# A change to a kernel

A Trainium2 kernel in Tile for eight cores. Each change is traced through the code before it is run; then its result is given, and at the end why.

## The inputs

From the reference program:

~~~python
D_MODEL = 1024
BATCH = 1
SEQ = 512
DEPTH = 1
HEAD_DIM = 64
FOX_HEADS = 8
MOBA_HEADS = 8
FOX_WIDTH = FOX_HEADS * HEAD_DIM
MOBA_WIDTH = MOBA_HEADS * HEAD_DIM
ROPE_DIM = HEAD_DIM // 4
ROPE_THETA = 500000.0
FOX_Q_BLOCK = 128
FOX_FORGET_BIAS = 2.0
MOBA_BLOCK = 256
MOBA_TOPK = 3
MOBA_Q_CHUNK = 32
RMS_EPS = 1e-6
IN_SPLITS = (FOX_WIDTH, FOX_WIDTH, FOX_WIDTH, FOX_WIDTH,
             MOBA_WIDTH, MOBA_WIDTH, MOBA_WIDTH, MOBA_WIDTH,
             D_MODEL, D_MODEL, FOX_HEADS)
IN_WIDTH = 4 * FOX_WIDTH + 4 * MOBA_WIDTH + 2 * D_MODEL + FOX_HEADS
kernel_name = "fox_moba_gated_hybrid"
_drawn_inputs = setup_float32
def setup_float32(seed: int = 0) -> dict:
    key = jax.random.key(0)
    ks = jax.random.split(key, 12)
    f32 = jnp.float32
    x = jax.random.normal(ks[0], (BATCH, SEQ, D_MODEL), f32)
    norm_g = 1.0 + 0.02 * jax.random.normal(ks[1], (DEPTH, D_MODEL), f32)
    w_in = jax.random.normal(ks[2], (DEPTH, D_MODEL, IN_WIDTH), f32) * D_MODEL ** -0.5
    b_f = FOX_FORGET_BIAS + 0.1 * jax.random.normal(ks[3], (DEPTH, FOX_HEADS), f32)
    b_gate = 0.02 * jax.random.normal(ks[4], (DEPTH, 2, D_MODEL), f32)
    fox_q_g = 1.0 + 0.02 * jax.random.normal(ks[5], (DEPTH, HEAD_DIM), f32)
    fox_k_g = 1.0 + 0.02 * jax.random.normal(ks[6], (DEPTH, HEAD_DIM), f32)
    moba_q_g = 1.0 + 0.02 * jax.random.normal(ks[7], (DEPTH, HEAD_DIM), f32)
    moba_k_g = 1.0 + 0.02 * jax.random.normal(ks[8], (DEPTH, HEAD_DIM), f32)
    w_fox = jax.random.normal(ks[9], (DEPTH, FOX_WIDTH, D_MODEL), f32) * FOX_WIDTH ** -0.5
    w_moba = jax.random.normal(ks[10], (DEPTH, MOBA_WIDTH, D_MODEL), f32) * MOBA_WIDTH ** -0.5
    w_out = jax.random.normal(ks[11], (DEPTH, D_MODEL, D_MODEL), f32) * D_MODEL ** -0.5
    return {"x": x, "norm_g": norm_g, "w_in": w_in, "b_f": b_f, "b_gate": b_gate,
            "fox_q_g": fox_q_g, "fox_k_g": fox_k_g, "moba_q_g": moba_q_g,
            "moba_k_g": moba_k_g, "w_fox": w_fox, "w_moba": w_moba, "w_out": w_out}
def setup_float32(seed=0):
    import zlib
    import numpy as np
    out = dict(_drawn_inputs(seed))
    spreads = {}
    factors = {'norm_g': 8.0,
     'b_f': 6.431,
     'b_gate': 8.0,
     'fox_q_g': 8.0,
     'fox_k_g': 8.0,
     'moba_q_g': 8.0,
     'moba_k_g': 8.0}
    for name, (base, spread) in spreads.items():
        noise = np.random.default_rng([zlib.crc32(name.encode()), seed]).standard_normal(out[name].shape)
        drawn = base * np.exp(spread * noise) if base else spread * noise
        out[name] = __import__('jax').numpy.asarray(drawn.astype(out[name].dtype))
    for name, factor in factors.items():
        out[name] = (out[name] * factor).astype(out[name].dtype)
    return out
def setup_inputs():
    return {k: jnp.asarray(v).astype(jnp.bfloat16) for k, v in setup_float32(0).items()}
~~~

## The kernel

This version passes the check below. Parts that the changes do not touch are left out, as marked.

~~~python
import numpy as np
import ml_dtypes
import concourse.bass as bass
import concourse.tile as tile
from concourse import mybir
from concourse.replica_groups import get_cc_xor_peer_info
ACT = mybir.ActivationFunctionType
ALU = mybir.AluOpType
AX = mybir.AxisListType
BF = mybir.dt.bfloat16
F32 = mybir.dt.float32
F32R = mybir.dt.float32r
GROUPS = [list(range(8))]
EPS = 1e-6
NEG = -1e30
def input_shard_spec():
    return {"b_gate": (None, "core_a", None)}
def _tables():
    half = 8
    inv = 500000.0 ** (-np.arange(half, dtype=np.float64) * 2.0 / 16)
# ... lines 21 to 24 left out
    T = np.concatenate([c16, s16, c16, s16], 0).astype(np.float32)
    P = np.zeros((2, 128, 128), np.float32)
    S = np.zeros((2, 128, 128), np.float32)
    for w in range(2):
        for j in range(16):
            P[w, 64 + j, 32 * w + j] = 1.0
            if j < 8:
                P[w, 64 + j + 8, 32 * w + 16 + j] = -1.0
            else:
                P[w, 64 + j - 8, 32 * w + 16 + j] = 1.0
            S[w, 32 * w + j, 64 + j] = 1.0
            S[w, 32 * w + 16 + j, 64 + j] = 1.0
    D = np.eye(128, dtype=np.float32)
    D[64:80] = 0
    blk = np.zeros((128, 128), np.float32)
    blk[:64, :64] = 1
    blk[64:, 64:] = 1
    mask = np.where(np.arange(128)[None, :] <= np.arange(128)[:, None], 0.0, NEG)
# ... lines 43 to 60 stand in the diff
            o["uses"].add(alloc[1])
        for u in o["uses"]:
            if not alloc or alloc[1] != u:
                o["deps"] += [p["name"] for p in self.ops if p["alloc"] and p["alloc"][1] == u]
        self.ops.append(o)
        self.by[name] = o
    def issue(self, order, alt):
        for name in order.split():
            o = self.by[name]
            NM = NC[0].get_next_instruction_name()
            (o["alt"][2] if name in alt.split() else o["fn"])()
            print("PLANOP", name, NM, NC[0].get_next_instruction_name())
def kernel(tc: tile.TileContext, ins: dict, outs: list) -> None:
    nc = tc.nc
    NC.append(nc)
    out = outs[0]
    x = ins["x"]
    w = ins["w_in"][0]
# ... lines 79 to 81 left out
    with (
        tc.sbuf_pool(name="cst", bufs=1) as cst,
        tc.sbuf_pool(name="big", bufs=1) as big,
        tc.sbuf_pool(name="wk", bufs=2) as wk,
        tc.psum_pool(name="psa", bufs=3) as psa,
        tc.psum_pool(name="psb", bufs=2) as psb,
        tc.psum_pool(name="psc", bufs=2) as psc,
        tc.psum_pool(name="psy", bufs=1) as psy,
    ):
        def mm_tile(dt=F32):
            return psc.tile([128, 512], dt, name="mm", tag="mm")
        def a_tile(name):
            return psa.tile([128, 512], F32, name=name, tag="a")
        def b_tile(name, shape=(128, 512), dt=F32):
            return psb.tile(list(shape), dt, name=name, tag="b")
        xs = big.tile([128, 4, 1024], BF, name="xs")
        xv = x[0].rearrange("(t p) d -> p t d", p=128)
        for t in range(3):
            nc.sync.dma_start(out=xs[:, t, :], in_=xv[:, t, :])
        pid = nc.sync.partition_id()
        wv4 = w[:, 0:4096].rearrange("(k p) (a b c) -> b p k a c", p=128, a=2, b=4)
        wqk = big.tile([128, 2, 8, 2, 64], BF, name="wqk")
        for b in range(2):
            for a in range(2):
                nc.sync.dma_start(out=wqk[:, b, :, a, :], in_=wv4[b][:, :, a, bass.ds(pid * 64, 64)])
            if b == 0:
                nc.sync.dma_start(out=xs[:, 3, :], in_=xv[:, 3, :])
        cm = cst.tile([128, 7, 128], BF, name="cm")
# ... lines 110 to 124 left out
        for hb in range(2):
            nc.sync.dma_start(
                out=wg[:, hb],
                in_=w[:, bass.ds(goff + (4096 + hb * 512), 128)].rearrange("(k p) c -> p k c", p=128),
            )
        wfm = big.tile([128, 8, 1024], BF, name="wfm")
        for half in range(2):
            cs = slice(half * 512, half * 512 + 512)
            nc.sync.dma_start(out=wfm[0:64, :, cs], in_=ins["w_fox"][0].rearrange("(h p) c -> p h c", p=64)[:, :, cs])
            nc.sync.dma_start(out=wfm[64:128, :, cs],
                              in_=ins["w_moba"][0].rearrange("(h p) c -> p h c", p=64)[:, :, cs])
        xres = big.tile([128, 512], BF, name="xres")
        for hc in range(2):
            nc.sync.dma_start(out=xres[hc * 64:hc * 64 + 64, :],
                              in_=x[0, bass.ds(pid * 64, 64), hc * 512:hc * 512 + 512])
        wo = big.tile([128, 8, 1024], BF, name="wo")
        wov = ins["w_out"][0].rearrange("(k p) c -> p k c", p=128)
        for half in range(2):
            nc.sync.dma_start(out=wo[:, half * 4:half * 4 + 4, :], in_=wov[:, half * 4:half * 4 + 4, :])
        ones = cst.tile([128, 128], BF, name="ones")
        nc.vector.memset(ones[:], 1.0)
        wide = cst.tile([128, 512], BF, name="wide")
        nc.gpsimd.memset(wide[:], 1.0)
        grow = cst.tile([8, 128], BF, name="grow")
        nc.scalar.dma_start(out=grow[:], in_=ins["norm_g"][0].rearrange("(k p) -> k p", p=128))
        ident = cst.tile([128, 128], BF, name="ident")
        nc.gpsimd.affine_select(out=ident[:], in_=ones[:], pattern=[[-1, 128]], compare_op=ALU.is_equal,
                                fill=0.0, base=0, channel_multiplier=1)
        nc.scalar.preload_act_table_set("natural_log_exp_and_others")
        hrow = cst.tile([2, 128], BF, name="hrow")
        for i, nm in enumerate(("q", "k")):
            nc.gpsimd.dma_start(out=hrow[i:1 + i, 0:64], in_=ins[f"fox_{nm}_g"][0:1, :])
            nc.gpsimd.dma_start(out=hrow[i:1 + i, 64:128], in_=ins[f"moba_{nm}_g"][0:1, :])
        gpid = nc.gpsimd.partition_id()
        brow = cst.tile([2, 128], BF, name="brow")
        for hb in range(2):
            nc.gpsimd.dma_start(
                out=brow[hb:1 + hb, :],
                in_=ins["b_gate"][0, 0:1, bass.ds((gpid % 4) * 128 + hb * 512, 128)],
            )
        bfb = cst.tile([128, 1], BF, name="bfb")
        nc.gpsimd.dma_start(out=bfb[:], in_=ins["b_f"][0:1, bass.ds(gpid, 1)].to_broadcast([128, 1]))
        blk = cm[:, 5, :]
        mask = cm[:, 6, :]
        epsb = cst.tile([128, 1], F32, name="epsb")
        nc.vector.memset(epsb[:], EPS)
        identr = cst.tile([128, 128], F32R, name="identr")
        hT32 = big.tile([128, 8, 512], F32R, name="hT32")
        hT16 = big.tile([128, 8, 512], BF, name="hT16")
        ss = cst.tile([128, 4], F32, name="ss")
        junk = big.tile([128, 1024], BF, name="junk")
# ... lines 176 to 182 stand in the diff
        ET = mybir.EngineType
        order = tc.manual_schedule(engines={ET.PE, ET.Activation, ET.DVE, ET.Pool})
        order.__enter__()
        ya = psy.tile([128, 4, 128], F32, name="ya")
        def warm(n):
            for _ in range(n):
                nc.tensor.matmul(ya[:].rearrange("p a b -> p (a b)"), lhsT=ones[:], rhs=wide[:], start=True, stop=True)
# ... lines 190 to 256 stand in the diff
        qk0 = [big_(f"qk0_{i}", (128, 512), F32R) for i in range(2)]
# ... lines 258 to 283 stand in the diff
        halves = [slice(0, 256), slice(256, 512)]
        for j in range(2):
            def mm_k(j=j):
                tl[f"p1{j}"] = b_tile("p1")
# ... lines 288 to 309 stand in the diff
                tl[f"R{i}"] = a_tile("R")
                nc.tensor.matmul(tl[f"R{i}"][:], lhsT=pd[:, 0, i, :], rhs=qk0[i][:], start=True, stop=True)
            def mm_pq(i=i):
                tl[f"pq{i}"] = a_tile("pq")
                nc.tensor.matmul(tl[f"pq{i}"][:], lhsT=pd[:, 1, i, :], rhs=qk0[i][:], start=True, stop=False)
# ... lines 315 to 333 stand in the diff
        for t2 in range(2):
            for j in range(2):
                t = 2 * t2 + j
                def mm_v(t2=t2, j=j, t=t):
                    if j == 0:
                        tl[f"v{t2}"] = b_tile("v", (128, 2, 256))
# ... lines 340 to 352 stand in the diff
            out=fl[:], in0=fl[:], scalar1=bff[:]))
        plan.op("fb", "DVE", .07, ["fa"], lambda: nc.vector.tensor_scalar_mul(out=au[:], in0=fl[:], scalar1=-1.0))
        plan.op("fc", "DVE", .07, ["fb"], lambda: nc.vector.tensor_tensor(out=au[:], in0=fl[:], in1=au[:], op=ALU.min))
        plan.op("fd", "ACT", .1, ["fc"], lambda: nc.scalar.activation(au[:], au[:], ACT.Exp))
        plan.op("fe", "ACT", .1, ["fd"], lambda: nc.scalar.activation(au[:], au[:], ACT.Ln, bias=1.0))
        plan.op("ff", "DVE", .07, ["fe"], lambda: nc.vector.scalar_tensor_tensor(
            out=nlf[:], in0=fl[:], scalar=0.0, in1=au[:], op0=ALU.min, op1=ALU.subtract))
        plan.op("lfb", "DVE", .34, ["ff"], lambda: nc.vector.tensor_scalar(
            out=lfb[:], in0=nlf[:].unsqueeze(2).to_broadcast([128, 4, 128]), scalar1=-1.0, scalar2=None, op0=ALU.mult))
        def mm_c():
            tl["cp"] = mm_tile()
            for t in range(4):
                nc.tensor.matmul(tl["cp"][:, t * 128:512], lhsT=lfb[:, t, :], rhs=tri[:, 0:512 - t * 128],
# ... lines 366 to 392 stand in the diff
                    if c == 0:
# ... lines 394 to 400 stand in the diff
                out=us[n][:], in0=tl[n][:], in1=rb[:], op=ALU.mult), uses=[n])
            nb = 0.0 if n == "z" else nbg[:, int(n[1]):int(n[1]) + 1]
            plan.op(f"{n}e", "ACT", .6, [f"{n}u", "nbg", "tbl"], lambda n=n, nb=nb: nc.scalar.activation(
                es[n][:], us[n][:], ACT.Tanh, scale=0.5, bias=nb))
            if n != "z":
                o_ = G[:, :, int(n[1]), :]
                i_ = es[n][:].rearrange("p (a b) -> p a b", a=8)
                plan.op(f"{n}s", "Pool", 1.45, [f"{n}e"], lambda o_=o_, i_=i_: nc.gpsimd.tensor_scalar(
# ... lines 409 to 418 stand in the diff
        for qt in range(4):
            n = (qt + 1) * 128
            for h in range(2):
                c = f"{qt}{h}"
                hs = slice(64 * h, 64 * h + 64)
                def mm_S(qt=qt, h=h, n=n, hs=hs, c=c):
                    s_ = tl["S" + c] = a_tile("s")
                    a_, b_ = (qT[hs], kT[hs]) if h else (QF, KF)
                    nc.tensor.matmul(s_[:, 0:n], lhsT=a_[:, qt * 128:n], rhs=b_[:, 0:n], start=True, stop=False)
                    nc.tensor.matmul(s_[:, qt * 128:n], lhsT=ident[:], rhs=mask, start=False, stop=True)
                m, l, pe_, ps, dg = (big.tile([128, w_], d, name=f"{nm}{c}") for nm, w_, d in (
                    ("m", 1, F32), ("l", 1, F32), ("pe", 512, BF), ("ps", 512, BF), ("dg", 128, BF)))
                def mm_T(qt=qt, c=c, pe_=pe_, dg=dg):
                    pt = tl["T" + c] = b_tile("pt")
                    for kt in range(qt + 1):
                        ks = slice(kt * 128, kt * 128 + 128)
# ... lines 435 to 441 stand in the diff
                        nc.scalar.activation(pe_[:, 0:n], tl["S" + c][:, 0:n], ACT.Exp, bias=m[:], accum_out=l[:]),
                        uses=["S" + c])
                plan.op("l" + c, "DVE", .08, ["e" + c], lambda l=l: nc.vector.reciprocal(l[:], l[:]))
                plan.op("d" + c, "DVE", .17, ["l" + c], lambda l=l, dg=dg: nc.vector.tensor_scalar(
                    out=dg[:], in0=ident[:], scalar1=l[:], scalar2=None, op0=ALU.mult),
                    alt=("ACT", .22, lambda l=l, dg=dg: nc.scalar.activation(dg[:], ident[:], ACT.Copy, scale=l[:])))
                plan.op("T" + c, "PE", .11 + .066 * (qt + 1), ["d" + c], mm_T, alloc=("b", "T" + c))
                plan.op("E" + c, "DVE", .065 + w1, ["T" + c], lambda c=c, n=n, ps=ps: nc.vector.tensor_copy(
                    out=ps[:, 0:n], in_=tl["T" + c][:, 0:n]), uses=["T" + c],
                    alt=("ACT", .05 + n / 1200, lambda c=c, n=n, ps=ps: nc.scalar.activation(
                        ps[:, 0:n], tl["T" + c][:, 0:n], ACT.Copy)))
                pst[qt, h] = ps
            def mm_V(qt=qt):
                for kt in range(qt + 1):
                    for h in range(2):
                        hs = slice(64 * h, 64 * h + 64)
                        nc.tensor.matmul(ya[hs, qt, :], lhsT=vs[:, kt, hs],
                                         rhs=pst[qt, h][:, kt * 128:(kt + 1) * 128], start=kt == 0, stop=kt == qt)
            plan.op(f"V{qt}", "PE", .11 + .066 * (qt + 1), [f"E{qt}0", f"E{qt}1"] + ["vs0", "vs1"][:1 + qt // 2], mm_V)
            def send(qt=qt):
                for arm in tc.SwitchCoreId([ET.Pool], n=128):
                    rk = arm.logical % 8
                    for dst in (2 * qt, 2 * qt + 1):
                        if dst != rk:
                            p = peer_of(arm, dst ^ rk)
                            cc.remote_dma(Yr[:, rk, :], Y[:, qt, dst % 2 * 64:dst % 2 * 64 + 64], remote_sem=sy,
                                          local_sem=sl, pid=p.peer_pid, routing_id=p.peer_routing_id,
                                          dma_engine_mask=p.peer_dma_mask)
                    if rk // 2 == qt:
                        nc.gpsimd.tensor_copy(out=Yr[:, rk, :], in_=Y[:, qt, rk % 2 * 64:rk % 2 * 64 + 64])
            plan.op(f"Y{qt}", "DVE", .2, [f"V{qt}", "gz"], lambda qt=qt: nc.vector.scalar_tensor_tensor(
                out=Y[:, qt, :], in0=ya[:, qt, :], scalar=0.5, in1=gz[:, qt * 128:qt * 128 + 128],
                op0=ALU.mult, op1=ALU.mult))
            plan.op(f"X{qt}", "Pool", .25, [f"Y{qt}"], send, tail=.3)
        def send_g():
# ... lines 477 to 483 stand in the diff
                cc.wait_inc(sy, tot, acquire=[Yr[:]])
            cc.wait_inc(sg, tl["ginc"], acquire=[Gr[:]])
            ops = [mm_tile() for _ in range(2)]
            tord = tc.manual_schedule(engines={ET.PE, ET.DVE, ET.Activation})
            tord.__enter__()
            for j in range(2):
# ... lines 490 to 518 stand in the diff
                else:
# ... lines 520 to 528 stand in the diff
            tord.__exit__(None, None, None)
            for j in range(2):
                for arm in tc.SwitchCoreId([ET.Pool], n=128):
                    if arm.logical % 8 == 0:
                        tot = sum(get_cc_xor_peer_info(arm.logical ^ s, s, node_id_4=0).peer_dma_mask.bit_count()
                                  for s in range(1, 8))
                        cc.wait_inc((so0, so1)[j], tot, acquire=[gbuf[:, j, :, :]])
        with tc.collective(replica_groups=GROUPS, shared_outs=[Gr[:], Yr[:], gbuf[:]], sems=6) as cc:
            sg, sy, sl, slb, so0, so1 = cc.sems
            plan.issue(ORDER, ALT)
            order.__exit__(None, None, None)
            tail()
            for arm in tc.SwitchCoreId([ET.Pool], n=128):
                rk = arm.logical % 8
                bits = [peer_of(arm, x).peer_dma_mask.bit_count() for x in range(8)]
                tot = sum(bits[1:]) + (2 * bits[rk] if rk else 0)
                cc.wait_inc(sl, tot, acquire_for_writing=[Y[:], osb[:]], block_collective=True)
# ... lines 546 to 552 stand in the diff
~~~

## The check

Each version is built for the chip and then run in the instruction-level simulator with its race detector on. The run must end, and the outputs must be finite and agree with the reference within bounds. A version can fail by a data race, a semaphore race, a deadlock, NaN or inf, wrong values, a read of memory that it has not written, or a refusal by the build. The simulator fills memory that was never written with NaN and refuses most reads of bytes that still belong to an earlier tile. Tile gives a tile its slot at its first write; tiles of one tag take their slots in the order in which the code first writes them, while other ready work may be reordered; a deadlock over slots is found when the kernel is built.

## Change 1, to the kernel above

~~~diff
--- before.py
+++ after.py
@@ -43,18 +43,20 @@
     C = np.concatenate([P[0], P[1], D, S[0], S[1], blk, mask.astype(np.float32)], 1)
     return T, C.astype(ml_dtypes.bfloat16)
 ORDER = """
-q rbc bff me0 qk0_0 bp k0 nbg sq0 v0 qk0_10 v1 sq10 R0 vs0 v2 U0 v3 fl0 blk0 vs1 k1 ln0 fl1 fa fb ex0 fc me1
-qk0_11 fd rbp fe sq11 ff R1 lfb rb blk1 U1 pq1 ln1 pq0 sel0 ex1 sel1 f0 cp tbl f1 QF zp0 S01 KF chi S31 m01 zp1
-m31 e01 zp2 clo e31 S21 zp3 l01 m21 S10 l31 S30 zu e21 g1p0 m30 d31 g1p1 ze d01 l21 T31 m10 e30 T01 d21 S00 gz
-g1p2 E01 e10 m00 g1p3 l30 E31 e00 S20 S11 d30 g0p0 m20 l00 T21 l10 g1u e20 T30 g0p1 E21 d10 E30 l20 g0p2 d00 g1e
-m11 T00 d20 g0p3 e11 E00 g1s T20 T10 l11 g0u E20 V3 E10 V0 d11 V2 g0e T11 Y0 Y2 E11 Y3 X0 g0s X2 V1 X3 Y1 XG X1
+onesr Ta0 ss0 gp Tb0 gx Tb1 ss1 Ha0 Ta1 Hb0 W1 Hb1 Ha1 gbuf Tb2 hp c00 Ta2 Hb2 W2 c01 Ha2 ss2 Ta3 tri gains Tb3
+qa Ha3 QF1 Hb3 c10 c11 ss3 bp q nbg pd10 h3 sel k0 pd11 sq0 pd00 me bff pd01 lnv Dm h2 k1 qk0_10 qk0_0 r sq10
+me0 Dr h1 qk0_11 blk0 pq0 R0 me1 ln0 U0 R1 sq11 v2 ex0 U1 blk1 h0 sel0 v3 f0 ln1 rbp vs1 v0 QF rb fl1 v1 ex1 pq1
+vs0 sel1 fl0 zp0 fa f1 zp1 fb fc KF S21 fd zp2 m21 fe tbl zp3 ff lfb S01 S11 zu cp e21 m01 m11 g1p0 e01 l21 g1p1
+chi d21 l01 d01 e11 S31 clo g1p2 ze l11 m31 T21 S30 gz E21 d11 S20 m30 e31 g0p0 g0p1 m20 e30 l31 g0p2 e20 S00
+l30 T11 d30 d31 S10 m00 E11 T30 e00 m10 g1p3 E30 l20 l00 d20 T31 e10 g1u T20 E31 g0p3 l10 E20 d10 V3 g1e g0u T10
+V2 d00 E10 g1s T01 g0e Y3 T00 Y2 E01 E00 g0s V1 V0 X2 Y1 XG X3 Y0 X1 X0
 """
-ALT = "g0s g1s gz E01 d10 E10 E11 E20 E30 d31 "
+ALT = "Hb0 h0 h1 Hb2 h2 c00 c01 Dm g0s gz d00 E00 E01 d10 E21 E30 d31 E31"
 NC = []
 class Plan:
     def __init__(self):
         self.ops, self.by = [], {}
-    def op(self, name, eng, dur, deps, fn, alloc=None, uses=(), rel=0.0, tail=0.0, alt=None):
+    def op(self, name, eng, dur, deps, fn=None, alloc=None, uses=(), rel=0.0, tail=0.0, alt=None):
         o = dict(name=name, eng=eng, dur=dur, deps=list(deps), fn=fn, alloc=alloc, uses=set(uses), rel=rel, tail=tail,
                  alt=alt)
         if alloc:
@@ -176,7 +178,7 @@
         Gr = big.tile([128, 8, 128], BF, name="Gr")
         Y = big.tile([128, 4, 128], BF, name="Y")
         Yr = big.tile([128, 8, 64], BF, name="Yr")
-        mT = big.tile([128, 8, 64], BF, name="mT")
+        mT = big.tile([128, 4, 128], BF, name="mT")
         osb = big.tile([128, 2, 256], BF, name="osb")
         gbuf = big.tile([128, 2, 8, 256], BF, name="gbuf")
         wqk32 = big.tile([128, 2, 8, 128], F32R, name="wqk32")
@@ -190,67 +192,8 @@
         bff = cst.tile([128, 1], F32, name="bff")
         nc.vector.tensor_copy(out=identr[:], in_=ident[:])
         gx = cst.tile([128, 8], F32, name="gx")
-        def cast_w(eng, i):
-            for a in range(2):
-                o, iw = wqk32[:, i, :, a * 64:a * 64 + 64], wqk[:, i, :, a, :]
-                if eng is nc.scalar:
-                    nc.scalar.activation(o, iw, ACT.Copy)
-                else:
-                    eng.tensor_copy(out=o, in_=iw)
         for _ in range(22):
             nc.tensor.matmul(ya[:, 0, :], lhsT=ones[:], rhs=ones[:], start=True, stop=True)
-        for t in range(4):
-            ts = slice(t * 128, t * 128 + 128)
-            if t == 3:
-                tps = [psa.tile([128, 5, 128], BF, name="tp3", tag="a") for _ in range(2)]
-            else:
-                tp = b_tile("tp", (128, 8, 128), BF)
-            for k in range(8):
-                dstk = tp[:, k, :] if t < 3 else tps[k // 5][:, k % 5, :]
-                nc.tensor.transpose(dstk, xs[:, t, k * 128:(k + 1) * 128], ident[:])
-                if t == 0 and k == 3:
-                    gp = psc.tile([128, 8], BF, name="gp", tag="mm")
-                    nc.tensor.transpose(gp[:], grow[:], ident[0:8, 0:8])
-                    nc.vector.tensor_copy(out=gx[:], in_=gp[:])
-            warm((0, 3, 3, 0)[t])
-            gxb = gx[:].unsqueeze(2)
-            if t < 3:
-                nc.vector.tensor_tensor(out=hT32[:, :, ts], in0=tp[:], in1=gxb.to_broadcast([128, 8, 128]), op=ALU.mult)
-                nc.scalar.activation(junk[:], xs[:, t, :], ACT.Square, accum_out=ss[:, t:t + 1])
-            else:
-                nc.vector.tensor_tensor(out=hT32[:, 0:5, ts], in0=tps[0][:],
-                                        in1=gxb[:, 0:5].to_broadcast([128, 5, 128]), op=ALU.mult)
-                for k in range(5, 8):
-                    nc.scalar.activation(hT32[:, k, ts], tps[1][:, k - 5, :], ACT.Copy, scale=gx[:, k:k + 1])
-                nc.scalar.activation(junk[:], xs[:, t, :], ACT.Square, accum_out=ss[:, t:t + 1])
-            if t == 1:
-                cast_w(nc.gpsimd, 0)
-            nc.gpsimd.tensor_copy(out=hT16[:, :, ts], in_=hT32[:, :, ts])
-        hp = psc.tile([128, 2], BF, name="hp", tag="mm")
-        nc.tensor.transpose(hp[:], hrow[:], ident[0:2, 0:2])
-        warm(4)
-        gains = cst.tile([128, 2], F32, name="gains")
-        nc.vector.tensor_copy(out=gains[:], in_=hp[:])
-        pd = cst.tile([128, 2, 2, 128], F32R, name="pd")
-        for i in range(2):
-            nc.vector.tensor_scalar_mul(out=pd[:, 0, i, :], in0=cm[:, i, :], scalar1=gains[:, i:1 + i])
-            nc.vector.tensor_scalar_mul(out=pd[:, 1, i, :], in0=cm[:, 2, :], scalar1=gains[:, i:1 + i])
-        tri = cst.tile([128, 512], F32R, name="tri")
-        nc.gpsimd.affine_select(out=tri[:], in_=ones[:, 0:1].to_broadcast([128, 512]), pattern=[[1, 512]],
-                                compare_op=ALU.is_ge, fill=0.0, base=0, channel_multiplier=-1)
-        QF, KF = [big.tile([128, 512], F32R, name=f"{nm}F") for nm in "QK"]
-        nc.gpsimd.memset(QF[64:128, :].bitcast(F32), 1.0 / 32)
-        nc.gpsimd.memset(gbuf[:].rearrange("p a b c -> p (a b c)").bitcast(F32), 0.0)
-        sel = cst.tile([64, 2, 128], F32R, name="sel")
-        nc.vector.tensor_copy(out=sel[:], in_=cm[0:64, 3:5, :])
-        cast_w(nc.scalar, 1)
-        lnv = cst.tile([128, 4], F32, name="lnv")
-        nc.scalar.activation(lnv[:], ss[:], ACT.Ln, scale=1.0 / 1024, bias=epsb[:])
-        r = cst.tile([128, 4], F32, name="r")
-        nc.scalar.activation(r[:], lnv[:], ACT.Exp, scale=-0.5)
-        mebc = cst.tile([128, 4, 128], F32R, name="mebc")
-        nc.vector.tensor_scalar(out=mebc[:], in0=ss[:].unsqueeze(2).to_broadcast([128, 4, 128]), scalar1=EPS / 16,
-                                scalar2=64 * EPS * EPS, op0=ALU.mult, op1=ALU.add)
         plan = Plan()
         tl = {}
         big_ = lambda nm, shape, dt: big.tile(list(shape), dt, name=nm)
@@ -258,26 +201,97 @@
         sqs = [big_(f"sqs_{i}", (128, 512), BF) for i in range(2)]
         rq = [big_(f"rq{i}", (128, 512), F32) for i in range(2)]
         Us = [big_(f"U{i}", (64, 512), F32R) for i in range(2)]
-        qT, kT = [big_(f"qkT{i}", (128, 512), F32R) for i in range(2)]
+        qT, kT, QF, KF = [big_(nm, (128, 512), F32R) for nm in ("qT", "kT", "QF", "KF")]
         vs = big_("vs", (128, 4, 128), BF)
-        fl = cst.tile([128, 4], F32, name="fl")
-        au = cst.tile([128, 4], F32, name="au")
-        nlf = cst.tile([128, 4], F32, name="nlf")
-        lfb = cst.tile([128, 4, 128], F32R, name="lfb")
-        rbc = cst.tile([128, 4, 128], F32R, name="rbc")
+        fl, au, nlf, me, lnv, r = [cst.tile([128, 4], F32, name=nm) for nm in ("fl", "au", "nlf", "me", "lnv", "r")]
+        lfb, Dm, Dr = [big_(nm, (128, 4, 128), F32R) for nm in ("lfb", "Dm", "Dr")]
         rb = cst.tile([128, 512], F32, name="rb")
-        nbg = cst.tile([128, 2], F32, name="nbg")
+        nbg, gains = [cst.tile([128, 2], F32, name=nm) for nm in ("nbg", "gains")]
         us = {n: big_(f"u_{n}", (128, 512), F32) for n in ("z", "g0", "g1")}
         es = {n: big_(f"e_{n}", (128, 512), F32) for n in ("z", "g0", "g1")}
         gz = big_("gz", (128, 512), F32)
         G = big.tile([128, 8, 2, 64], BF, name="G")
-        def A(o, i, f, **kw):
-            return lambda: nc.scalar.activation(o(), i(), f, **kw)
-        def mm_q():
-            tl["p0"] = a_tile("p0")
-            for k in range(8):
-                nc.tensor.matmul(tl["p0"][:], lhsT=wqk32[:, 0, k, :], rhs=hT32[:, k, :], start=k == 0, stop=k == 7)
-        plan.op("q", "PE", 2.1, [], mm_q, alloc=("a", "p0"))
+        pd = cst.tile([128, 2, 2, 128], F32R, name="pd")
+        sel = cst.tile([64, 2, 128], F32R, name="sel")
+        onesr = cst.tile([128, 128], F32R, name="onesr")
+        tri = cst.tile([128, 512], F32R, name="tri")
+        bc4 = lambda ap: ap.unsqueeze(2).to_broadcast([128, 4, 128])
+        idb = identr[:].unsqueeze(1).to_broadcast([128, 4, 128]).bitcast(F32)
+        def mm_gp():
+            tl["gp"] = psc.tile([128, 8], BF, name="gp", tag="mm")
+            nc.tensor.transpose(tl["gp"][:], grow[:], ident[0:8, 0:8])
+        plan.op("gp", "PE", .12, [], mm_gp, alloc=("c", "gp"), rel=12.0)
+        plan.op("gx", "DVE", .07, ["gp"], lambda: nc.vector.tensor_copy(out=gx[:], in_=tl["gp"][:]), uses=["gp"])
+        gxb = gx[:].unsqueeze(2)
+        for t, rel in enumerate((11.62, 12.42, 13.22, 15.57)):
+            ts = slice(t * 128, t * 128 + 128)
+            for nm, k0, k1 in (("a", 0, 5), ("b", 5, 8)):
+                def mm_T0(t=t, nm=nm, k0=k0, k1=k1):
+                    pool, tag = (psa, "a") if nm == "a" else (psb, "b")
+                    tp = tl[f"x{nm}{t}"] = pool.tile([128, k1 - k0, 128], BF, name="tp" + nm, tag=tag)
+                    for k in range(k0, k1):
+                        nc.tensor.transpose(tp[:, k - k0, :], xs[:, t, k * 128:(k + 1) * 128], ident[:])
+                plan.op(f"T{nm}{t}", "PE", (k1 - k0) * (.107 if t < 2 else .053), [], mm_T0, alloc=(nm, f"x{nm}{t}"),
+                        rel=rel)
+            ha = lambda t=t, ts=ts: nc.vector.tensor_tensor(
+                out=hT32[:, 0:5, ts], in0=tl[f"xa{t}"][:], in1=gxb[:, 0:5].to_broadcast([128, 5, 128]), op=ALU.mult)
+            def hb_act(t=t, ts=ts):
+                for k in range(5, 8):
+                    nc.scalar.activation(hT32[:, k, ts], tl[f"xb{t}"][:, k - 5, :], ACT.Copy, scale=gx[:, k:k + 1])
+            hb = lambda t=t, ts=ts: nc.vector.tensor_tensor(
+                out=hT32[:, 5:8, ts], in0=tl[f"xb{t}"][:], in1=gxb[:, 5:8].to_broadcast([128, 3, 128]), op=ALU.mult)
+            plan.op(f"Ha{t}", "DVE", .735, [f"Ta{t}", "gx"], ha, uses=[f"xa{t}"])
+            plan.op(f"Hb{t}", "ACT", .76, [f"Tb{t}", "gx"], hb_act, uses=[f"xb{t}"], alt=("DVE", .47, hb))
+            if t in (1, 2):
+                plan.op(f"W{t}", "PE", .75, [f"Ta{t}", f"Tb{t}"], lambda: warm(3))
+            plan.op(f"h{t}", "Pool", .98, [f"Ha{t}", f"Hb{t}"], lambda ts=ts: nc.gpsimd.tensor_copy(
+                out=hT16[:, :, ts], in_=hT32[:, :, ts]),
+                alt=("ACT", .95, lambda ts=ts: nc.scalar.activation(hT16[:, :, ts], hT32[:, :, ts], ACT.Copy)))
+            plan.op(f"ss{t}", "ACT", 1.04, [], lambda t=t: nc.scalar.activation(
+                junk[:], xs[:, t, :], ACT.Square, accum_out=ss[:, t:t + 1]), rel=rel)
+        for i, rels in enumerate(((14.08, 14.81), (16.3, 17.04))):
+            for a in range(2):
+                o_, i_ = wqk32[:, i, :, a * 64:a * 64 + 64], wqk[:, i, :, a, :]
+                plan.op(f"c{i}{a}", "Pool", .55, [], lambda o_=o_, i_=i_: nc.gpsimd.tensor_copy(out=o_, in_=i_),
+                        rel=rels[a], alt=("ACT", .52, lambda o_=o_, i_=i_: nc.scalar.activation(o_, i_, ACT.Copy)))
+        sall = [f"ss{t}" for t in range(4)]
+        plan.op("lnv", "ACT", .19, sall, lambda: nc.scalar.activation(
+            lnv[:], ss[:], ACT.Ln, scale=1.0 / 1024, bias=epsb[:]))
+        plan.op("r", "ACT", .1, ["lnv"], lambda: nc.scalar.activation(r[:], lnv[:], ACT.Exp, scale=-0.5))
+        plan.op("me", "DVE", .07, sall, lambda: nc.vector.tensor_scalar(
+            out=me[:], in0=ss[:], scalar1=EPS / 16, scalar2=64 * EPS * EPS, op0=ALU.mult, op1=ALU.add))
+        for nm, D, v in (("Dm", Dm, me), ("Dr", Dr, r)):
+            plan.op(nm, "Pool", 1.22, [nm.replace("Dm", "me").replace("Dr", "r")], lambda D=D, v=v: nc.gpsimd.tensor_tensor(
+                out=D[:], in0=idb, in1=bc4(v[:]), op=ALU.mult),
+                alt=("DVE", .55, lambda D=D, v=v: nc.vector.tensor_tensor(out=D[:], in0=idb, in1=bc4(v[:]), op=ALU.mult)))
+        plan.op("onesr", "DVE", .14, [], lambda: nc.vector.tensor_copy(out=onesr[:], in_=ones[:]))
+        def mm_hp():
+            tl["hp"] = psc.tile([128, 2], BF, name="hp", tag="mm")
+            nc.tensor.transpose(tl["hp"][:], hrow[:], ident[0:2, 0:2])
+        plan.op("hp", "PE", .11, [], mm_hp, alloc=("c", "hp"), rel=13.4)
+        plan.op("gains", "DVE", .07, ["hp"], lambda: nc.vector.tensor_copy(out=gains[:], in_=tl["hp"][:]), uses=["hp"])
+        for i in range(2):
+            plan.op(f"pd0{i}", "DVE", .2, ["gains"], lambda i=i: nc.vector.tensor_scalar_mul(
+                out=pd[:, 0, i, :], in0=cm[:, i, :], scalar1=gains[:, i:1 + i]), rel=17.75)
+            plan.op(f"pd1{i}", "DVE", .2, ["gains"], lambda i=i: nc.vector.tensor_scalar_mul(
+                out=pd[:, 1, i, :], in0=cm[:, 2, :], scalar1=gains[:, i:1 + i]), rel=17.75)
+        plan.op("sel", "DVE", .2, [], lambda: nc.vector.tensor_copy(out=sel[:], in_=cm[0:64, 3:5, :]), rel=17.75)
+        plan.op("tri", "Pool", .56, [], lambda: nc.gpsimd.affine_select(
+            out=tri[:], in_=ones[:, 0:1].to_broadcast([128, 512]), pattern=[[1, 512]], compare_op=ALU.is_ge,
+            fill=0.0, base=0, channel_multiplier=-1))
+        plan.op("QF1", "Pool", .45, [], lambda: nc.gpsimd.memset(QF[64:128, :].bitcast(F32), 1.0 / 32))
+        plan.op("gbuf", "Pool", 1.73, [], lambda: nc.gpsimd.memset(
+            gbuf[:].rearrange("p a b c -> p (a b c)").bitcast(F32), 0.0))
+        for nm, cs, dep in (("qa", slice(0, 384), []), ("q", slice(384, 512), ["qa"])):
+            def mm_q(nm=nm, cs=cs):
+                if nm == "qa":
+                    tl["p0"] = a_tile("p0")
+                for k in range(8):
+                    nc.tensor.matmul(tl["p0"][:, cs], lhsT=wqk32[:, 0, k, :], rhs=hT32[:, k, cs], start=k == 0,
+                                     stop=k == 7)
+            hs_ = [f"H{x_}{t}" for x_ in "ab" for t in (range(3) if nm == "qa" else (3,))]
+            plan.op(nm, "PE", 1.4 if nm == "qa" else .53, dep + hs_ + ["c00", "c01"], mm_q,
+                    alloc=("a", "p0") if nm == "qa" else None, uses=["p0"])
         plan.op("qk0_0", "DVE", .6, ["q"], lambda: nc.vector.tensor_copy(out=qk0[0][:], in_=tl["p0"][:]), uses=["p0"])
         plan.op("sq0", "ACT", .48, ["q"], lambda: nc.scalar.activation(sqs[0][:], tl["p0"][:], ACT.Square),
                 uses=["p0"])
@@ -288,22 +302,19 @@
                 for k in range(8):
                     nc.tensor.matmul(tl[f"p1{j}"][:, 0:256], lhsT=wqk32[:, 1, k, :], rhs=hT32[:, k, halves[j]],
                                      start=k == 0, stop=k == 7)
-            plan.op(f"k{j}", "PE", 1.05, ["q"] + ["k0"][:j], mm_k, alloc=("b", f"p1{j}"))
+            plan.op(f"k{j}", "PE", 1.05, ["c10", "c11"] + [f"H{x_}{t}" for x_ in "ab" for t in (2 * j, 2 * j + 1)], mm_k, alloc=("b", f"p1{j}"))
         ev = lambda j: lambda: nc.vector.tensor_copy(out=qk0[1][:, halves[j]], in_=tl[f"p1{j}"][:, 0:256])
         sqf = lambda j: lambda: nc.scalar.activation(sqs[1][:, halves[j]], tl[f"p1{j}"][:, 0:256], ACT.Square)
         plan.op("qk0_10", "DVE", .33, ["k0"], ev(0), uses=["p10"])
         plan.op("sq11", "ACT", .26, ["k1"], sqf(1), uses=["p11"])
         plan.op("sq10", "ACT", .26, ["k0"], sqf(0), uses=["p10"])
         plan.op("qk0_11", "DVE", .33, ["k1"], ev(1), uses=["p11"])
-        plan.op("rbc", "DVE", .34, [], lambda: nc.vector.tensor_copy(
-            out=rbc[:], in_=r[:].unsqueeze(2).to_broadcast([128, 4, 128])))
-        plan.op("bff", "DVE", .07, [], lambda: nc.vector.tensor_copy(out=bff[:], in_=bfb[:]))
+        plan.op("bff", "DVE", .07, [], lambda: nc.vector.tensor_copy(out=bff[:], in_=bfb[:]), rel=17.9)
         for i in range(2):
             def mm_me(i=i):
                 tl[f"sp{i}"] = mm_tile()
-                for t in range(4):
-                    ts = slice(t * 128, t * 128 + 128)
-                    nc.tensor.matmul(tl[f"sp{i}"][:, ts], lhsT=mebc[:, t, :], rhs=identr[:], start=t == 0, stop=False)
+                nc.tensor.matmul(tl[f"sp{i}"][:], lhsT=onesr[:], rhs=Dm[:].rearrange("p a b -> p (a b)"), start=True,
+                                 stop=False)
             def mm_blk(i=i):
                 nc.tensor.matmul(tl[f"sp{i}"][:], lhsT=blk, rhs=sqs[i][:], start=False, stop=True)
             def mm_R(i=i):
@@ -315,19 +326,19 @@
             lo = slice(32 * i, 32 * i + 32)
             def mm_sel(i=i, lo=lo):
                 nc.tensor.matmul(tl[f"pq{i}"][:], lhsT=sel[lo, i, :], rhs=Us[i][lo, :], start=False, stop=True)
-            plan.op(f"me{i}", "PE", .46, ["q"], mm_me, alloc=("c", f"sp{i}"))
+            plan.op(f"me{i}", "PE", .27, ["Dm", "onesr"], mm_me, alloc=("c", f"sp{i}"))
             sqd = ["sq0"] if i == 0 else ["sq10", "sq11"]
             qd = ["qk0_0"] if i == 0 else ["qk0_10", "qk0_11"]
-            plan.op(f"blk{i}", "PE", .27, [f"me{i}"] + sqd, mm_blk, uses=[f"sp{i}"])
+            plan.op(f"blk{i}", "PE", .27, [f"me{i}"] + sqd, mm_blk, uses=[f"sp{i}"], rel=17.75)
             plan.op(f"ln{i}", "ACT", .48, [f"blk{i}"], lambda i=i: nc.scalar.activation(
                 rq[i][:], tl[f"sp{i}"][:], ACT.Ln, scale=1.0 / 64), uses=[f"sp{i}"])
             plan.op(f"ex{i}", "ACT", .52, [f"ln{i}"], lambda i=i: nc.scalar.activation(
                 rq[i][:], rq[i][:], ACT.Exp, scale=-0.5))
-            plan.op(f"R{i}", "PE", .27, qd, mm_R, alloc=("a", f"R{i}"))
-            plan.op(f"U{i}", "DVE", .6, [f"R{i}"], lambda i=i, lo=lo: nc.vector.tensor_tensor(
+            plan.op(f"R{i}", "PE", .27, qd + [f"pd0{i}"], mm_R, alloc=("a", f"R{i}"))
+            plan.op(f"U{i}", "DVE", .6, [f"R{i}"], rel=18.2, fn= lambda i=i, lo=lo: nc.vector.tensor_tensor(
                 out=Us[i][lo, :], in0=tl[f"R{i}"][lo, :], in1=tab[lo, :], op=ALU.mult), uses=[f"R{i}"])
-            plan.op(f"pq{i}", "PE", .27, qd, mm_pq, alloc=("a", f"pq{i}"))
-            plan.op(f"sel{i}", "PE", .37, [f"U{i}", f"pq{i}"], mm_sel, uses=[f"pq{i}"])
+            plan.op(f"pq{i}", "PE", .27, qd + [f"pd1{i}"], mm_pq, alloc=("a", f"pq{i}"))
+            plan.op(f"sel{i}", "PE", .37, [f"U{i}", f"pq{i}", "sel"], mm_sel, uses=[f"pq{i}"])
             plan.op(f"f{i}", "DVE", .6, [f"sel{i}", f"ex{i}"], lambda i=i: nc.vector.scalar_tensor_tensor(
                 out=(qT, kT)[i][:], in0=tl[f"pq{i}"][:], scalar=0.125 if i == 0 else 1.0, in1=rq[i][:],
                 op0=ALU.mult, op1=ALU.mult), uses=[f"pq{i}"])
@@ -340,13 +351,13 @@
                     for k in range(8):
                         nc.tensor.matmul(tl[f"v{t2}"][:, j, 0:129], lhsT=hT16[:, k, t * 128:(t + 1) * 128],
                                          rhs=wv[:, k, :], start=k == 0, stop=k == 7)
-                plan.op(f"v{t}", "PE", .55, ["q"] + ([f"v{t - 1}"] if j else []), mm_v,
+                plan.op(f"v{t}", "PE", .55, [f"h{t}"] + ([f"v{t - 1}"] if j else []), mm_v, rel=20.1,
                         alloc=("b", f"v{t2}") if j == 0 else None, uses=[f"v{t2}"])
             rr = r[:, 2 * t2:2 * t2 + 2].unsqueeze(2)
-            plan.op(f"fl{t2}", "DVE", .07, [f"v{2 * t2 + 1}"], lambda t2=t2, rr=rr: nc.vector.tensor_tensor(
+            plan.op(f"fl{t2}", "DVE", .07, [f"v{2 * t2 + 1}", "r"], lambda t2=t2, rr=rr: nc.vector.tensor_tensor(
                 out=fl[:, 2 * t2:2 * t2 + 2].unsqueeze(2), in0=tl[f"v{t2}"][:, :, 128:129], in1=rr, op=ALU.mult),
                 uses=[f"v{t2}"])
-            plan.op(f"vs{t2}", "DVE", .34, [f"v{2 * t2 + 1}"], lambda t2=t2, rr=rr: nc.vector.tensor_tensor(
+            plan.op(f"vs{t2}", "DVE", .34, [f"v{2 * t2 + 1}", "r"], lambda t2=t2, rr=rr: nc.vector.tensor_tensor(
                 out=vs[:, 2 * t2:2 * t2 + 2, :], in0=tl[f"v{t2}"][:, :, 0:128], in1=rr.to_broadcast([128, 2, 128]),
                 op=ALU.mult), uses=[f"v{t2}"])
         plan.op("fa", "DVE", .13, ["fl0", "fl1", "bff"], lambda: nc.vector.tensor_scalar_add(
@@ -366,27 +377,25 @@
                                  start=t == 0, stop=t == 3)
         plan.op("QF", "Pool", .6, ["f0"], lambda: nc.gpsimd.tensor_copy(out=QF[0:64, :], in_=qT[0:64, :]))
         plan.op("KF", "Pool", .6, ["f1"], lambda: nc.gpsimd.tensor_copy(out=KF[0:64, :], in_=kT[0:64, :]))
-        plan.op("cp", "PE", .7, ["lfb"], mm_c, alloc=("c", "cp"))
+        plan.op("cp", "PE", .7, ["lfb", "tri"], mm_c, alloc=("c", "cp"))
         plan.op("chi", "ACT", .48, ["cp"], lambda: nc.scalar.activation(KF[64:128, :], tl["cp"][64:128, :], ACT.Copy),
                 uses=["cp"], alt=("DVE", .6, lambda: nc.vector.tensor_copy(out=KF[64:128, :], in_=tl["cp"][64:128, :])))
         plan.op("clo", "DVE", .6, ["chi"], lambda: nc.vector.tensor_tensor(
             out=KF[96:128, :], in0=tl["cp"][96:128, :], in1=KF[96:128, :].bitcast(F32), op=ALU.subtract), uses=["cp"])
         def mm_rb():
             tl["rbp"] = mm_tile()
-            for t in range(4):
-                nc.tensor.matmul(tl["rbp"][:, t * 128:t * 128 + 128], lhsT=rbc[:, t, :], rhs=identr[:],
-                                 start=True, stop=True)
+            nc.tensor.matmul(tl["rbp"][:], lhsT=onesr[:], rhs=Dr[:].rearrange("p a b -> p (a b)"), start=True, stop=True)
         def mm_bp():
             tl["bp"] = mm_tile(BF)
             nc.tensor.transpose(tl["bp"][:, 0:2], brow[:], ident[0:2, 0:2])
-        plan.op("rbp", "PE", .46, ["rbc"], mm_rb, alloc=("c", "rbp"))
+        plan.op("rbp", "PE", .27, ["Dr", "onesr"], mm_rb, alloc=("c", "rbp"))
         plan.op("rb", "ACT", .48, ["rbp"], lambda: nc.scalar.activation(rb[:], tl["rbp"][:], ACT.Copy), uses=["rbp"])
-        plan.op("bp", "PE", .11, ["q"], mm_bp, alloc=("c", "bp"))
+        plan.op("bp", "PE", .11, [], mm_bp, alloc=("c", "bp"), rel=16.3)
         plan.op("nbg", "DVE", .07, ["bp"], lambda: nc.vector.tensor_scalar_mul(
             out=nbg[:], in0=tl["bp"][:, 0:2], scalar1=0.5), uses=["bp"])
         plan.op("tbl", "ACT", 1.28, ["ln0", "ln1", "fe"], lambda: nc.scalar.preload_act_table_set("exp_and_others"))
         lhs = {"z": lambda k: wz[:, k, :], "g0": lambda k: wg[:, 0, k, :], "g1": lambda k: wg[:, 1, k, :]}
-        for n, rel in (("z", 21.6), ("g0", 23.2), ("g1", 24.7)):
+        for n, rel in (("z", 21.6), ("g0", 23.0), ("g1", 24.5)):
             prev = None
             for c in range(4):
                 def mm_p(n=n, c=c):
@@ -394,7 +403,7 @@
                         tl[n] = mm_tile()
                     for k in (2 * c, 2 * c + 1):
                         nc.tensor.matmul(tl[n][:], lhsT=lhs[n](k), rhs=hT16[:, k, :], start=k == 0, stop=k == 7)
-                plan.op(f"{n}p{c}", "PE", .53, [prev or "q"], mm_p, alloc=("c", n) if c == 0 else None, uses=[n],
+                plan.op(f"{n}p{c}", "PE", .53, [prev] if prev else ["h0", "h1", "h2", "h3"], mm_p, alloc=("c", n) if c == 0 else None, uses=[n],
                         rel=rel)
                 prev = f"{n}p{c}"
             plan.op(f"{n}u", "DVE", .6, [prev, "rb"], lambda n=n: nc.vector.tensor_tensor(
@@ -409,10 +418,12 @@
                     out=o_, in0=i_, scalar1=0.5, scalar2=0.5, op0=ALU.mult, op1=ALU.add),
                     alt=("DVE", .55, lambda o_=o_, i_=i_: nc.vector.tensor_scalar(
                         out=o_, in0=i_, scalar1=0.5, scalar2=0.5, op0=ALU.mult, op1=ALU.add)))
-        plan.op("gz", "Pool", 1.5, ["ze", "zu"], lambda: nc.gpsimd.scalar_tensor_tensor(
+        def gz_pool():
+            nc.gpsimd.tensor_scalar(out=es["z"][:], in0=es["z"][:], scalar1=1.0, scalar2=None, op0=ALU.add)
+            nc.gpsimd.tensor_tensor(out=gz[:], in0=es["z"][:], in1=us["z"][:], op=ALU.mult)
+        plan.op("gz", "DVE", .6, ["ze", "zu"], lambda: nc.vector.scalar_tensor_tensor(
             out=gz[:], in0=es["z"][:], scalar=1.0, in1=us["z"][:], op0=ALU.add, op1=ALU.mult),
-            alt=("DVE", .6, lambda: nc.vector.scalar_tensor_tensor(
-                out=gz[:], in0=es["z"][:], scalar=1.0, in1=us["z"][:], op0=ALU.add, op1=ALU.mult)))
+            alt=("Pool", 2.75, gz_pool))
         def peer_of(arm, xor):
             return get_cc_xor_peer_info(arm.logical, xor, node_id_4=0)
         pst = {}
@@ -435,7 +446,7 @@
                         nc.tensor.matmul(pt[:, ks], lhsT=pe_[:, ks], rhs=dg[:], start=True, stop=True)
                 w1 = n / 960
                 plan.op("S" + c, "PE", n * .000514 + .07,
-                        ["f0", "f1"] if h else ["QF", "KF", "chi", "clo"], mm_S, alloc=("a", "S" + c))
+                        ["f0", "f1"] if h else ["QF", "QF1", "KF", "chi", "clo"], mm_S, alloc=("a", "S" + c))
                 plan.op("m" + c, "DVE", .065 + w1, ["S" + c], lambda c=c, m=m, n=n: nc.vector.tensor_reduce(
                     out=m[:], in_=tl["S" + c][:, 0:n], axis=AX.X, op=ALU.max, negate=True), uses=["S" + c])
                 plan.op("e" + c, "ACT", .24 + n / 1200, ["m" + c], lambda c=c, m=m, l=l, n=n, pe_=pe_:
@@ -477,7 +488,7 @@
             tl["ginc"] = cc.remote_dma_broadcast_einops(
                 Gr[:], G[:].rearrange("p s h t -> p s (h t)"), remote_sem=sg, rearrange="R p S f -> S p R f",
                 local_sem=slb)
-        plan.op("XG", "Pool", .1, ["g0s", "g1s"], send_g, tail=.2)
+        plan.op("XG", "Pool", .1, ["g0s", "g1s", "gbuf"], send_g, tail=.2)
         def tail():
             for arm in tc.SwitchCoreId([ET.Pool], n=128):
                 tot = sum(peer_of(arm, x).peer_dma_mask.bit_count() for x in range(1, 8))
@@ -490,29 +501,25 @@
                 nc.tensor.matmul(ops[j][:, 0:256], lhsT=ident[:], rhs=xres[:, j * 256:j * 256 + 256],
                                  start=True, stop=False)
             warm(6)
-            fms = [(a_tile("f0"), a_tile("m0")), (b_tile("f1"), b_tile("m1"))]
-            for half in range(2):
-                fp, mp = fms[half]
-                for c in range(4):
-                    cs = slice((half * 4 + c) * 128, (half * 4 + c) * 128 + 128)
+            fms = [a_tile("fm") for _ in range(3)] + [b_tile("fm")]
+            for c in range(4):
+                for i in range(2):
+                    cs = slice((i * 4 + c) * 128, (i * 4 + c) * 128 + 128)
                     for h in range(8):
-                        for p, rs in ((fp, slice(0, 64)), (mp, slice(64, 128))):
-                            nc.tensor.matmul(p[:, c * 64:c * 64 + 64], lhsT=wfm[rs, h, cs], rhs=Yr[rs, h, :],
+                        for g, rs in enumerate((slice(0, 64), slice(64, 128))):
+                            o0 = g * 128 + i * 64
+                            nc.tensor.matmul(fms[c][:, o0:o0 + 64], lhsT=wfm[rs, h, cs], rhs=Yr[rs, h, :],
                                              start=h == 0, stop=h == 7)
-                t1 = wk.tile([128, 4, 64], F32, name="t1")
-                t2 = wk.tile([128, 4, 64], F32, name="t2")
-                gs = slice(half * 64, half * 64 + 64)
-                for t_, p, g0 in ((t1, fp, 0), (t2, mp, 4)):
-                    nc.vector.tensor_tensor(out=t_[:], in0=p[:, 0:256].rearrange("p (a b) -> p a b", a=4),
-                                            in1=Gr[:, g0:g0 + 4, gs], op=ALU.mult)
-                nc.vector.tensor_tensor(out=mT[:, half * 4:half * 4 + 4, :], in0=t1[:], in1=t2[:], op=ALU.add)
-            for cts, js in ((range(0, 4), (0, 1)), (range(4, 8), (0, 1))):
-                for j in js:
-                    for ct in cts:
-                        for hc in range(2):
-                            nc.tensor.matmul(ops[j][hc * 64:hc * 64 + 64, 0:256], lhsT=mT[:, ct, :],
-                                             rhs=wo[:, ct, hc * 512 + j * 256:hc * 512 + j * 256 + 256],
-                                             start=False, stop=ct == 7)
+                t1 = wk.tile([128, 2, 128], BF, name="t1")
+                nc.vector.tensor_tensor(out=t1[:], in0=fms[c][:, 0:256].rearrange("p (a b) -> p a b", a=2),
+                                        in1=Gr[:].rearrange("p (g c) b -> p g c b", g=2)[:, :, c, :], op=ALU.mult)
+                nc.vector.tensor_tensor(out=mT[:, c, :], in0=t1[:, 0, :], in1=t1[:, 1, :], op=ALU.add)
+            for j, c in ((0, 0), (0, 1), (1, 0), (0, 2), (1, 1), (0, 3), (1, 2), (1, 3)):
+                for i in range(2):
+                    for hc in range(2):
+                        nc.tensor.matmul(ops[j][hc * 64:hc * 64 + 64, 0:256], lhsT=mT[:, c, i * 64:i * 64 + 64],
+                                         rhs=wo[:, i * 4 + c, hc * 512 + j * 256:hc * 512 + j * 256 + 256],
+                                         start=False, stop=c == 3 and i == 1)
             for j in range(2):
                 if j == 0:
                     nc.scalar.activation(osb[:, j, :], ops[j][:, 0:256], ACT.Copy)
@@ -520,9 +527,7 @@
                     nc.vector.tensor_copy(out=osb[:, j, :], in_=ops[j][:, 0:256])
                 for arm in tc.SwitchCoreId([ET.Pool], n=128):
                     rk = arm.logical % 8
-                    if rk == 0:
-                        nc.gpsimd.tensor_copy(out=gbuf[:, j, 0, :], in_=osb[:, j, :])
-                    else:
+                    if rk:
                         p = peer_of(arm, rk)
                         cc.remote_dma(gbuf[:, j, rk, :], osb[:, j, :], remote_sem=(so0, so1)[j], local_sem=sl,
                                       pid=p.peer_pid, routing_id=p.peer_routing_id, dma_engine_mask=p.peer_dma_mask)
@@ -546,7 +551,13 @@
             cc.wait_inc(slb, nc.gpsimd.remote_dma_broadcast_local_sem_inc, acquire_for_writing=[G[:]],
                         block_collective=True)
         for j in range(2):
-            for hc, eng in enumerate((nc.sync, nc.scalar)):
+            for hc in range(2):
                 c0 = hc * 512 + j * 256
                 hs = slice(hc * 64, hc * 64 + 64)
-                eng.dma_start(out=out[0, :, c0:c0 + 256].rearrange("(r t) c -> t r c", t=64), in_=gbuf[hs, j, :, :])
+                nc.scalar.dma_start(out=out[0, 0:64, c0:c0 + 256], in_=osb[hs, j, :])
+        for j in range(2):
+            for hc in range(2):
+                c0 = hc * 512 + j * 256
+                hs = slice(hc * 64, hc * 64 + 64)
+                nc.sync.dma_start(out=out[0, 64:512, c0:c0 + 256].rearrange("(r t) c -> t r c", t=64),
+                                  in_=gbuf[hs, j, 1:8, :])
~~~

### Trace

Step 1, the hunks in order.
- ORDER, ALT: the issue sequence for PE, ACT, DVE and Pool is rewritten; `op` gets a default `fn`.
- `mT` goes from [128,8,64] to [128,4,128].
- The prologue (transposes, `hT32`, casts, `gains`, `pd`, `tri`, `sel`, `r`) leaves straight code. It becomes plan ops on tags "a", "b", "mm".
- `mebc` and `rbc` become `Dm` and `Dr` with `onesr`; q is split into `qa` and `q`.
- Dependencies of k, me, R, pq, sel, v, fl, vs, cp, rbp, bp, the first chunks zp0, g0p0 and g1p0, S and XG are edited.
- `gz` now defaults to DVE, with a two-instruction Pool alternative.
- Tail: four `fms` banks (three "a", one "b"), bf16 `t1`, a new order into `ops`.
- Core 0 no longer copies `osb` to `gbuf`; the output is written from `osb` (rows 0-63) and `gbuf[hs, j, 1:8, :]`.

Step 2. Can tag "a" (three slots) deadlock? First writes run Ta0, Ta1, Ta2, Ta3, qa, pq0, R0, R1, pq1, S21, S01, S11, S31, and so on. Ta3 needs Ta0 freed by `Ha0`, issued long before. qa needs `Ha1`, also earlier; pq0 and R0 take the slots freed by `Ha2` and `Ha3`. R1 follows `qk0_0`, `sq0`, `U0`; pq1 follows `U1` and `f0`. S31 follows e21, e01, e11. S00 follows e30 and e20; S10 follows e31. No first write needs a reader issued later.

Step 3. Tag "b" (two slots): Tb2 follows `Hb0`, Tb3 follows `Hb1`, and k0 and k1 follow `Hb2` and `Hb3`. v2 takes p10, whose readers `qk0_10` and `sq10` precede it. v0 takes p11, after `sq11` and `qk0_11`. T21 comes after `fl0` and `vs0`; afterwards each T follows an E that frees a slot: T31 after E30, T20 while only T31 is live, T10 after E31 and E20. Tag "mm": gp, hp, bp, me0, me1, rbp, z, cp, g1, g0. The text `ln1 rbp`, `rb` before `cp`, `zu cp`, and `clo` before `g0p0` each put the release first. No cycle over slots.

Step 4. Is anything read before it is written? `gp ... gx` stands before Hb0 and Ha0. `c00`, `c01` precede qa; `c10`, `c11` precede k0. All four ss ops precede `me` and `lnv`; `r` precedes `Dr` and the fl ops. `h2`, `h3` precede v2, v3, and `h1`, `h0` precede v1, v0. `tri` precedes cp, `QF1` the S with h=0, `sel` precedes sel0, and `tbl` comes after `fe`. Every name has a writer ahead of it.

Step 5. Do `Dm` and `onesr` compute what `mebc` and `identr` did? `Dm[p,t,j] = I[p,j]*me[p,t]`. Ones-transposed times Dm gives out[m, t*128+j] = me[j,t], broadcast over partitions. The old product gave the same: lhsT `mebc[k,t,m]` = me[k,t] against the identity. Free size is 512 fp32, one bank. `start=True` covers the bank, then `blk` adds with start=False. Equivalent; `Dr` likewise.

Step 6. `qa` writes columns 0:384 of p0 with eight matmuls, k=7 stopping. Then `q` starts on 384:512, and its first matmul clears the written-bits of the whole bank. Data stays, and nothing accumulates into 0:384 again, so the split is harmless. The groups are sequential.

Step 7. Output path: `gbuf[hs, j, 1:8, :]` is seven blocks of 64 rows, matching rows 64:512 under `(r t) c -> t r c` with r=7. Block 0 now comes from `osb`, which core 0 fills in the tail. Core 0 waits on `so0`/`so1` with `acquire=[gbuf[:, j, :, :]]`. The memset of `gbuf` precedes XG on Pool. Shapes agree.

Step 8. The tail's `fms` loop. The new lines are

`for h in range(8): for g, rs in enumerate((slice(0, 64), slice(64, 128))): o0 = g * 128 + i * 64`

`nc.tensor.matmul(fms[c][:, o0:o0 + 64], lhsT=wfm[rs, h, cs], rhs=Yr[rs, h, :], start=h == 0, stop=h == 7)`.

Formerly g=0 went to `fp` and g=1 to `mp`, two tiles in two banks. Now both go to one bank, `fms[c]`, over all 128 partitions. Do two groups stand open together there? For c=0, i=0:
- h=0, g=0: start, columns 0:64. Bits of the bank cleared, then set on 0:64; data = fox head 0.
- h=0, g=1: start, columns 128:192. The Trainium skill's PSUM page says a first matmul clears the bits over the whole 2 KiB bank in every quadrant it writes. Bits on 0:64 are now clear, with data kept; bits on 128:192 are set.
- h=1, g=0: start=False on 0:64. The bit is clear, so it overwrites; fox head 0's product is lost.
- h=1, g=1: bit set, adds correctly.
- h=2 to h=7, g=0: bits set again, adds. The sum is heads 1..7.

For i=1, columns 64:128 and 192:256 go the same way: the first start clears all bits, but the i=0 groups are finished and keep their data. Again g=0 loses h=0. The last trip, c=3, i=1 on the "b" tile, is identical. So every fox projection column, on every core, lacks head 0.

Step 9. Does a later line restore it? `t1` multiplies `fms[c][:, 0:256]` by `Gr`, and `mT` adds the halves; nothing adds head 0 back. The old code had no such overlap, since within `fp` each c group ended at h=7 before the next began. A missing fox head out of eight, in a gated sum that is projected into the output, is a large finite error. The values are finite because all bytes were written.

Step 10. The same lines also set K=64 row tiles at rows 0 and 64 writing one bank back to back. The PSUM page says different row tiles must not access one bank at the same time, and that Tile gives two TensorE instructions queue order only is all the code relies on. On the chip that could be a bank collision. Whether the race detector counts two matmuls of one in-order queue is not shown, so this stays possible.

Step 11. Remaining tail: `Gr[:].rearrange("p (g c) b -> p g c b", g=2)[:, :, c, :]` is [128,2,128], with b split 64 per i, matching `o0`. `mT[:, c, i*64:...]` pairs with `wo[:, i*4+c]`, as the old half*4+c did. The `ops` groups end at c==3 and i==1 and open with the identity matmul, one bank per j; the two hc halves write column tiles already opened by it. Correct.

Step 12. Weighing: slots, first writes, the diagonal broadcasts and the output split close. The lost head of step 8 is certain on every schedule; the row-tile conflict of step 10 is possible and ranks second. The forecast is a run that ends with finite outputs differing from the reference.

Verdict before the run: it gives wrong values (chance of passing: 6 in 100).

### Result

The version failed with a data race.

~~~text
concourse.bass_interp.WorkerRaceCondition: Worker process crashed during simulation: 3 (exit code 1), 5 (exit code 1), 6 (exit code 1), 7 (exit code 1)
Worker 3 raised bass_rust.PsumBankConflict: PSUM bank conflict (core 2): PE WRITE(fm_2221) and the earlier PE WRITE(fm_2221) both use PSUM bank 0, partitions 0-31, and nothing orders them: the earlier instruction is PE instruction #409 and engine PE is only synchronized with PE instructions through #395. PSUM collision: two Tensor Engine matmuls from different row tiles (stationary operands at SBUF partitions 0 and 64, tiling mode 64x128) write the same PSUM bank quadrant (partitions 0-127 and 0-127) without ordering. The PE array runs different row tiles of one tiling mode concurrently; on tr [cut]
Prior Instruction I-2225 :  PE Matmult wait:S[Pool_88]>=18 out=[dt.float32@fm_2221_set:[[512, 128], [1, 64]]] in=[dt.bfloat16@Yr_182_set:[[512, 64], [1, 64]], dt.bfloat16@wfm_141_set:[[8192, 64], [1, 128]]] start_tensor_calc=True stop_tensor_calc=False tile_size=(64, 128) tile_position=(0, 0) ldweights=False  layer=timed_kernel
Current Instruction I-2226 :  PE Matmult out=[dt.float32@fm_2221_set+128:[[512, 128], [1, 64]]] in=[dt.bfloat16@Yr_182_set+32768:[[512, 64], [1, 64]], dt.bfloat16@wfm_141_set+524288:[[8192, 64], [1, 128]]] start_tensor_calc=True stop_tensor_calc=False tile_size=(64, 128) tile_position=(64, 0) ldweights=False  layer=timed_kernel
Prior Instruction Traceback:
File "kernel.py", line 545, in kernel
tail()
File "kernel.py", line 511, in tail
nc.tensor.matmul(fms[c][:, o0:o0 + 64], lhsT=wfm[rs, h, cs], rhs=Yr[rs, h, :],
~~~

## Trying a fix

Step 10 found this: I-2225 (`tile_position=(0, 0)`) and I-2226 (`(64, 0)`) both write `fm_2221`, bank 0, unordered. Step 8's lost fox head stems from the same shared `fms[c]`. Repair needs one bank per `g`, with chunks alternating between two pairs.

~~~diff
--- before.py
+++ after.py
@@ -508,10 +508,12 @@
                     for h in range(8):
                         for g, rs in enumerate((slice(0, 64), slice(64, 128))):
-                            o0 = g * 128 + i * 64
-                            nc.tensor.matmul(fms[c][:, o0:o0 + 64], lhsT=wfm[rs, h, cs], rhs=Yr[rs, h, :],
+                            o0 = c // 2 * 128 + i * 64
+                            nc.tensor.matmul(fms[c % 2 * 2 + g][:, o0:o0 + 64], lhsT=wfm[rs, h, cs], rhs=Yr[rs, h, :],
                                              start=h == 0, stop=h == 7)
                 t1 = wk.tile([128, 2, 128], BF, name="t1")
-                nc.vector.tensor_tensor(out=t1[:], in0=fms[c][:, 0:256].rearrange("p (a b) -> p a b", a=2),
-                                        in1=Gr[:].rearrange("p (g c) b -> p g c b", g=2)[:, :, c, :], op=ALU.mult)
+                for g in range(2):
+                    nc.vector.tensor_tensor(out=t1[:, g, :],
+                                            in0=fms[c % 2 * 2 + g][:, c // 2 * 128:c // 2 * 128 + 128],
+                                            in1=Gr[:, g * 4 + c, :], op=ALU.mult)
                 nc.vector.tensor_tensor(out=mT[:, c, :], in0=t1[:, 0, :], in1=t1[:, 1, :], op=ALU.add)
             for j, c in ((0, 0), (0, 1), (1, 0), (0, 2), (1, 1), (0, 3), (1, 2), (1, 3)):
~~~

Each `fms` bank now receives one row tile only, and each group of eight heads closes before the next start in that bank, so both the collision and the lost head go. Four banks still suffice. Chunks 2 and 3 reuse banks that DVE reads for chunks 0 and 1, which Tile orders; those reads stand earlier in the code. Risks left are the bf16 `t1` and a second fault later in the tail or output path. Chance of passing: 84 in 100.

The patched version passed the check.

The pass confirms that one bank per `g` clears the conflict and leaves values within bounds; the patched version was not run on a chip. It cures the fault and keeps four banks. It gives up one DVE multiply per `c` for two, and chunk 2 or 3 now waits for DVE's reads of chunk 0 or 1 in the same bank.

## Why change 1 failed

The deciding rule stands in the Trainium skill's PSUM page and in the message: different row tiles of one tiling mode may run concurrently and must not write one bank without ordering, and PE queue order is no such ordering. Before the change the pair wrote `fp` and `mp`, two tiles in two banks. A chip is harmed too: the page measured error 1004 for such writes at 4 or more fp32 columns, and here there are 64.

The trace in hindsight. Step 10 reached the real cause and step 12 ranked it below step 8. Step 10 left the matter at "Whether the race detector counts two matmuls of one in-order queue is not shown, so this stays possible", as if queue order might be enough. The PSUM page it cited leaves the synchronization of different row tiles to software and reports a measured collision for such pairs. The first pair, h=0 with g=0 and g=1, already meets the condition, so the conflict comes before any value can be compared and should have ranked first. Step 12's forecast of a run that ends with finite outputs was therefore wrong.

Step 8's arithmetic follows the PSUM page's rule on written-bits. It describes a second real fault, but no run showed it alone, since the simulation stopped earlier. The patched version lacks it as well: each bank holds one group at a time, and a group's eight heads end before the next group in that bank starts.

To carry over. When an edit merges outputs of matmuls with K=64 or less, check whether matmuls from different row tiles, here stationary operands at partitions 0 and 64, now write one PSUM bank quadrant. For row tiles of one tiling mode, disjoint columns and PE queue order do not make that safe, and two interleaved groups that both use `start` there lose a partial sum.
